# A change to a kernel

A Trainium2 kernel in raw Bass. Each change is traced through the code before it is run; then its result is given, and at the end why.

## The inputs

From the reference program:

~~~python
D_MODEL = 1024
BATCH = 1
SEQ = 512
DEPTH = 2
N_MIXERS = 2
MIX_WIDTH = D_MODEL
X_WIDTH = D_MODEL // 4
N_X_HEADS = 4
X_HEAD_DIM = X_WIDTH // N_X_HEADS
SEQ_MIX_WIDTH = MIX_WIDTH - X_WIDTH
LIN_HEAD_DIM = 128
N_LIN_HEADS = SEQ_MIX_WIDTH // LIN_HEAD_DIM
CONV_WIDTH = 4
CHUNK = 64
SB_HEAD_DIM = 64
N_SB_HEADS = SEQ_MIX_WIDTH // SB_HEAD_DIM
SB_BLOCK = 128
N_MEM = 256
D_FF = 4 * D_MODEL
EPS = 1e-6
N_A_LAYERS = (DEPTH + 1) // 2
N_B_LAYERS = DEPTH // 2
IN_A = 4 * SEQ_MIX_WIDTH + 2 * N_LIN_HEADS + X_WIDTH
IN_B = 3 * SEQ_MIX_WIDTH + X_WIDTH
DEPTH_2 = 1
MEM_LEN = 256
POOL_WIDTH = D_MODEL // 2
POOL_WINDOWS = (2, 4, 8, 16)
POOL_GROUPS = len(POOL_WINDOWS)
POOL_GROUP_WIDTH = POOL_WIDTH // POOL_GROUPS
DIFF_HEADS = 4
DIFF_HEAD_DIM = 64
DIFF_V_DIM = 2 * DIFF_HEAD_DIM
Q_WIDTH = DIFF_HEADS * 2 * DIFF_HEAD_DIM
ATTN_WIDTH = DIFF_HEADS * DIFF_V_DIM
MIX_WIDTH_2 = POOL_WIDTH + ATTN_WIDTH
Q_BLOCK = 128
ROPE_THETA = 10000.0
CROSS_HEADS = 4
NORM_EPS = 1e-6
def setup_inputs(seed=0):
    out = dict(first_inputs(seed))
    for name, value in second_inputs(seed + 1).items():
        if name != "x":
            out[name + "_2"] = value
    return out
def setup_inputs(seed=0):
    import zlib
    import numpy as np
    out = dict(_drawn_inputs(seed))
    spreads = {}
    factors = {'mem_norm': 3.485,
     'dt_bias_a': 8.0,
     'g_mix_2': 8.0,
     'pool_scale_2': 8.0,
     'lambda_q1_2': 8.0,
     'lambda_k1_2': 8.0,
     'lambda_q2_2': 4.113,
     'lambda_k2_2': 8.0,
     'g_subln_2': 34.511,
     'g_cross_2': 8.0,
     'g_mem_2': 8.0,
     'g_mlp_2': 16.411,
     'g_final_2': 8.03}
    for name, (base, spread) in spreads.items():
        noise = np.random.default_rng([zlib.crc32(name.encode()), seed]).standard_normal(out[name].shape)
        drawn = base * np.exp(spread * noise) if base else spread * noise
        out[name] = jnp.asarray(drawn.astype(out[name].dtype))
    for name, factor in factors.items():
        out[name] = (out[name] * factor).astype(out[name].dtype)
    return out
~~~

## The kernel

This version passes the check below. Parts that the changes do not touch are left out, as marked.

~~~python
import numpy as np
import concourse.bass as bass
from concourse import mybir
from contextlib import ExitStack
F32 = mybir.dt.float32
F32R = mybir.dt.float32r
ALU = mybir.AluOpType
ACT = mybir.ActivationFunctionType
AX = mybir.AxisListType
P = 128
S = 512
D = 1024
KD = D // P
NB = S // P
# ... lines 15 to 39 left out
RING = len(KIND)
EMPTIED = {k: [2 * KIND[:u].count(k) for u in range(RING + 1)] for k in ("act", "dve")}
SPLITS = ["mem", "A.in", "A.mix", "A.mlp", "B.in", "B.mix", "B.mlp", "C.in", "mem2", "C.mix", "C.cross", "C.att", "C.mlp"]
SUMS = ["mem", "A.in", "A.post", "A.mlp", "A.post2", "B.in", "B.post", "B.mlp", "B.post2", "C.in", "mem2",
        "C.cross", "C.mlp", "final"]
PARAMS = [("mem_norm", KD), ("pre_mix0", KD), ("pre_mix1", KD), ("post_mix0", KD), ("post_mix1", KD),
          ("pre_mlp0", KD), ("pre_mlp1", KD), ("post_mlp0", KD), ("post_mlp1", KD),
          ("g_mix", KD), ("g_cross", KD), ("g_mem", KD), ("g_mlp", KD), ("g_final", KD),
# ... lines 48 to 53 left out
NPAR = _at
# ... lines 55 to 62 left out
SB_WID = [512, 384, 256, 128]
SB_ALL = 1280
DF_OFF = [896, 1024, 512, 0]
DF_WID = [128, 256, 384, 512]
# ... lines 67 to 77 stand in the diff
turned0 turned1
keys_in keys_x key_hi key_lo key_mm ck
"""
def program(nc, ws, xt_in, memt_in, memt2_in, par_in, con_in, rope_in, rcnt_in, out):
    ctx = ExitStack()
    with ctx:
        def sb(name, shape, dt=F32, scope=ctx, align=32):
            return scope.enter_context(nc.sbuf_tensor(name, shape, dt, align_bytes=align))
        sems = {}
# ... lines 87 to 90 left out
        RSC = sb("RSC", [P, NB])
# ... lines 92 to 94 left out
        MST = sb("MST", [P, 2, 4, NB])
        BG = sb("BG", [P, 12, NB])
        SC = sb("SC", [P, H_LIN, 8, NB])
# ... lines 98 to 110 left out
        XT = sb("XT", [P, KD, S])
# ... lines 112 to 114 left out
        Y = sb("Y", [P, KD, S])
        SQ = sb("SQ", [P, 4, S])
        SQA = sb("SQA", [P, S])
        RS = sb("RS", [P, S])
# ... lines 119 to 125 left out
        PS = ctx.enter_context(nc.psum_tensor("PS", [P, 8, 512], F32))
# ... lines 127 to 129 left out
        def par(name, i=0, n=1):
            return PAR[:, PCOL[name] + i:PCOL[name] + i + n]
# ... lines 132 to 177 left out
        with ExitStack() as sc:
# ... lines 179 to 183 left out
            COSIN = sb("COSIN", [P, 2, S], scope=sc)
            PA = sb("PA", [P, 2, 16 + S], scope=sc)
            LAM = sb("LAM", [P, 8], scope=sc)
            DST = sb("DST", [P, 5, 4 * NB], scope=sc)
# ... lines 188 to 205 left out
        SUM0, SUM1, COEF, RI0, RMSD = (DST[:, i, :] for i in range(5))
# ... lines 207 to 265 left out
        def emptied(kind, u, j, i=None, step=0):
            return lin(EMPTIED[kind][u] + j + 1, 2 * step, i)
        def early_bank(u, t):
            return PS[:, 7 * t if u == 0 else u, (0 if u == 0 else t * UC):(UC if u == 0 else (t + 1) * UC)]
        SQ_BASE = {name: 8 * n for n, name in enumerate(SUMS)}
        ADDS = [6 if name in ("A.post", "A.post2", "B.post", "B.post2", "final") else 7 for name in SUMS]
# ... lines 272 to 277 left out
        def bcast_done(n):
            return NORMS.index(n) + 1
        def copies_done(n):
            return sum(1 for x in NORMS[:bcast_done(n)] if x not in POSTS)
        def split_done(q, k):
            return 8 * SPLITS.index(q) + k + 1
        def added(m):
            return ADD_BASE[m // 8] + max(m % 8, 1)
        def mlp_tiles(L):
            return (UPH, UPL, HH, HL) if L == 2 else (HH, HL, UPH, UPL)
        def head_bank(h):
# ... lines 289 to 294 stand in the diff
        GATE_PLACES = {"scores": 0, "turn": 8, "weigh": 12, "every": 5}
        VALUE_PLACES = {"scores": 1, "turn": 16, "weigh": 24, "every": 10}
        STICK_PLACE = 62
        def value_bank(p):
# ... lines 299 to 308 left out
        def _(sp):
            for k in range(0, KD, 2):
                sp.dma_start(STG[0][:, k:k + 2, :].rearrange("p k n -> p (k n)"),
                             ws[0, :, k * UC:(k + 2) * UC]).then_inc(sems[f"first{k // 2}"], 16)
            sp.dma_start(STG[1][:, :, :].rearrange("p k n -> p (k n)"), ws[1]).then_inc(sems["load1"], 16)
            sp.wait_ge(sems["lo"], 1)
            sp.dma_start(STG[0][:, :, :].rearrange("p k n -> p (k n)"), ws[2]).then_inc(sems["load0"], 16)
            sp.dma_start(XT[:, 0:4, :], xt_in[:, 0:4, :]).then_inc(sems["x_in0"], 16)
            sp.dma_start(CON[:, :], con_in).then_inc(sems["const_in"], 16)
            sp.wait_ge(sems["lo"], 2)
            sp.dma_start(STG[1][:, :, :].rearrange("p k n -> p (k n)"), ws[3]).then_inc(sems["load1"], 16)
            sp.dma_start(XT[:, 4:8, :], xt_in[:, 4:8, :]).then_inc(sems["x_in1"], 16)
            sp.dma_start(PAR[:, P:NPAR], par_in[:, P:NPAR]).then_inc(sems["par_in"], 16)
            for first, end, skip in ((2, KEYS // 2, 0), (KEYS // 2, RING // 2, KEY_UNITS)):
                with sp.Fori(first, end) as i:
                    for j in range(2):
                        sp.wait_ge(sems["lo"], lin(j - 1, 2, i))
# ... lines 326 to 333 stand in the diff
        def _(pool):
            pool.memset(EPST[:, :], EPS).then_inc(sems["eps"], 1)
            pool.memset(ONE1[:, :], 1.0).then_inc(sems["eps"], 1)
            for e in range(2):
                pool.memset(CONV_IN[e][:, 0:3], 0.0).then_inc(sems["cb_zero"], 1)
            def sum_squares(name, n=S):
                base = SQ_BASE[name]
                a0 = ADD_BASE[SUMS.index(name)]
                for k in range(1, ADDS[SUMS.index(name)] + 1):
                    pool.wait_ge(sems["sq"], base + k + 1)
                    if k == 1:
                        if a0:
                            pool.wait_ge(sems["ss"], SUMS.index(name))
                        pool.tensor_tensor(SQA[:, 0:n], SQ[:, base % 4, 0:n], SQ[:, (base + 1) % 4, 0:n],
                                           ALU.add).then_inc(sems["sqa"], 1)
                    else:
                        pool.wait_ge(sems["sqa"], a0 + k - 1)
                        pool.tensor_tensor(SQA[:, 0:n], SQA[:, 0:n], SQ[:, (base + k) % 4, 0:n],
                                           ALU.add).then_inc(sems["sqa"], 1)
# ... lines 353 to 360 left out
            def zero_y(L):
                pool.wait_ge(sems["x_new"], 16 * L + 8)
                pool.memset(Y[:, :, :], 0.0).then_inc(sems["y_zero"], 1)
# ... lines 364 to 415 left out
            pool.dma_start(COSIN[:, :, :], rope_in).then_inc(sems["rope_in"], 16)
            sum_squares("C.in")
            pool.wait_ge(sems["x_new"], 32)
            pool.dma_start(RCNT, rcnt_in).then_inc(sems["rcnt_in"], 16)
            for t in range(8):
                pool.wait_ge(sems["emptied_dve"], emptied("dve", R0["C.qk"] + t // 2, t % 2))
                if t == 2:
# ... lines 423 to 429 stand in the diff
            sum_squares("mem2", MEM)
            pool.wait_ge(sems["ck"], 4)
            pool.wait_ge(sems["rs"], copies_done("mem2"))
            for r in range(KEY_UNITS):
                keys = CK[:, 2 * r:2 * r + 2, :]
                pool.tensor_tensor(keys, keys, RS2[:, :].unsqueeze(1).to_broadcast([P, 2, MEM]), ALU.mult).then_inc(sems["ck"], 1)
# ... lines 436 to 441 stand in the diff
            def mm(o, l, r, start, stop, **kw):
                return pe.matmul(o, l, r, start=start, stop=stop, **kw)
            def sum_tokens(name, nt=NB):
                m = SQ_BASE[name] + KD - 1
                alone = ADDS[SUMS.index(name)] == KD - 1
                pe.wait_ge(sems["sqa"], ADD_BASE[sums_done(name)])
                before = [x for x in NORMS if SUMS.index(x) < SUMS.index(name)]
                copied = sum(1 for x in before if x not in POSTS)
                if copied:
                    pe.wait_ge(sems["rs"], copied)
                if before and before[-1] in POSTS:
                    pe.wait_ge(sems["y_scaled"], 8 * POSTS.index(before[-1]) + KD)
                for b in range(nt):
                    last = mm(PS[:, 4, b:b + 1], blk(SQA[:, :], b), con("ones")[:, 0:1], b == 0, alone,
                              skip_group_check=True)
                if not alone:
                    pe.wait_ge(sems["sq"], m + 1)
                    for b in range(nt):
# ... lines 460 to 469 stand in the diff
                    kind = KIND[u - 2]
                    pe.wait_ge(sems[f"emptied_{kind}"], emptied(kind, u - 2, j, i, step))
            def product(u, i, step, xh, xl, split=None, between=None, tiles=2, ready="hl", halfway=None, beside=None,
# ... lines 473 to 599 left out
                        pe.wait_ge(sems["emptied_dve"], emptied("dve", R0["B.qk"] + 5, 0))
                    elif t % 2 == 0 and p < 3:
                        pe.wait_ge(sems["emptied_dve"], emptied("dve", R0["B.memq"], p - 1))
# ... lines 603 to 658 left out
                        pe.wait_ge(sems["emptied_dve"], emptied("dve", R0["C.cq"] + (2 if h == 0 else 3), 1))
# ... lines 660 to 695 left out
                        pe.wait_ge(sems["emptied_dve"], emptied("dve", R0[name] + r, j))
# ... lines 697 to 702 left out
            def mlp(L):
                name = "ABC"[L] + ".mlp"
                ub = R0[name]
# ... lines 706 to 784 left out
                        pe.wait_ge(sems["d_exp"], n + 1)
# ... lines 786 to 829 left out
                        pe.wait_ge(sems["rk"], n + 1)
# ... lines 831 to 850 left out
                            pe.wait_ge(sems["qd"], 3 * g + 3)
# ... lines 852 to 865 left out
                        pe.wait_ge(sems["qd"], 1)
                        decay_of_queries(2, 6)
                    if lv == 2:
                        pe.wait_ge(sems["qd"], 2)
                        key_rows(0, 7)
                        pe.wait_ge(sems["qd"], 3)
# ... lines 872 to 875 left out
                        pe.wait_ge(sems["rk"], 1)
# ... lines 877 to 880 left out
                        pe.wait_ge(sems["rk"], 2)
# ... lines 882 to 884 left out
                        pe.wait_ge(sems["qd"], 4)
                        decay_of_queries(5, 6)
                        pe.wait_ge(sems["qd"], 5)
                        norm_sums(0, 7)
                    if lv == 2:
                        pe.wait_ge(sems["qd"], 6)
                        key_rows(3, 6)
                        pe.wait_ge(sems["ow"], 1)
                        value_rows_of(3, 7)
                    if lv == 3:
                        pe.wait_ge(sems["rk"], 4)
# ... lines 896 to 901 left out
                        pe.wait_ge(sems["rk"], 5)
# ... lines 903 to 908 left out
                        pe.wait_ge(sems["rk"], 6)
                        norm_rows(2, 6)
                pe.wait_ge(sems["emptied_dve"], emptied("dve", R0["A.gate"] + 2, 1))
# ... lines 912 to 944 left out
            def stick_scores(n):
# ... lines 946 to 948 left out
                elif n == 1:
                    pe.wait_ge(sems["emptied_act"], emptied("act", R0["B.v"] + 2, 1))
# ... lines 951 to 997 left out
            def layer_c_mixer():
                def scores(h):
                    if h:
                        pe.wait_ge(sems["df_exp"], 8 * h)
                    for c, b in ((0, 1), (1, 3), (0, 3), (1, 2), (0, 2), (1, 0), (0, 0), (1, 1)):
# ... lines 1003 to 1006 left out
                        if b == 1:
                            last.then_inc(sems["df_s" if c else "df_b"], 1)
                def pooled(g):
                    pe.wait_ge(sems["pool_z"], g + 1)
                    if g >= 2:
                        pe.wait_ge(sems["mixed"], g - 1)
                    mm(PS[:, 6 + g % 2, :], par("w_pool", g * P, P), UT[:, g, 16:16 + S], True, True).then_inc(sems["pool_mm"], 1)
                def memory_part(r, t):
# ... lines 1015 to 1017 left out
                    if t == 0:
                        pe.wait_ge(sems["lo"], u + 1)
                        if r:
                            pe.wait_ge(sems["emptied_act"], emptied("act", u - 1, 1))
# ... lines 1022 to 1028 left out
                def turn(h, r):
# ... lines 1030 to 1032 left out
                    for j in ((0,), (1, 3), (2,))[r]:
                        for b in range(j, NB):
                            o = SB_OFF[j] + (b - j) * P - 512 * r
                            last = pe.transpose(PS[:, 7, o:o + P], DP0[h % 2][:, DF_OFF[b] + j * P:DF_OFF[b] + (j + 1) * P], I_)
                    last.then_inc(sems["df_tr"], 1)
                def apply(h, r):
                    pe.wait_ge(sems["df_at"], 3 * h + r + 1)
                    if h and r == 0:
                        pe.wait_ge(sems["df_sq"], h)
                    for j in ((0,), (1, 3), (2,))[r]:
                        last = mm(PS[:, 6, j * P:S], VC[:, h, j, :], DAT[:, SB_OFF[j]:SB_OFF[j] + SB_WID[j]], r == 0, r == 2,
# ... lines 1044 to 1050 stand in the diff
                scores(0)
                pooled(0)
                pooled(1)
                memory_part(0, 0)
# ... lines 1055 to 1071 left out
            def out_between_heads(u):
# ... lines 1073 to 1082 left out
                def head_sums(h):
                    pe.wait_ge(sems["df_sq"], h + 1)
                    for b in range(NB):
                        last = mm(PS[:, 7, NB * h + b:NB * h + b + 64], blk(SQ[:, h, :], b), con("ones")[:, 0:64], True, True)
                    if h == 3:
                        last.then_inc(sems["df_ss"], 1)
                def head_factors(h):
                    for b in range(NB):
                        last = mm(PS[:, 4 + h, b * P:(b + 1) * P], COEF[:, NB * h + b:NB * h + b + 1].to_broadcast([P, P]),
                                  I_, True, True)
                    last.then_inc(sems["df_bc"], 1)
                pe.wait_ge(sems["emptied_act"], emptied("act", R0["C.mem"] + 3, 1))
# ... lines 1095 to 1098 left out
                head_sums(0)
                tile_k(0)
                head_sums(1)
                head_sums(2)
# ... lines 1103 to 1109 stand in the diff
                head_factors(2)
                head_factors(3)
                for k in range(4, KD):
                    tile_k(k)
            def turn_keys(L):
                pe.wait_ge(sems["emptied_act"], emptied("act", R0["AB"[L] + ".mem"], 1))
                for f in range(2):
                    for t in range(MB):
                        last = pe.transpose(PS[:, 5 + L, f * MEM + t * P:f * MEM + (t + 1) * P], KR[L][:, t, f * P:(f + 1) * P], I_)
# ... lines 1119 to 1131 left out
            def beside_gate(n):
# ... lines 1133 to 1140 left out
                if n == 0:
                    pe.wait_ge(sems["emptied_dve"], emptied("dve", R0["A.bg"], 1))
# ... lines 1143 to 1155 left out
            memory_a = memory_beside(0, lambda h: MQ[(h % 2) * 64:(h % 2) * 64 + 64, h // 2, :],
                                     lambda h: KT_MEM[0][(h % 2) * 64:(h % 2) * 64 + 64, h // 2, :],
                                     lambda h, m: V_MEM[0][:, m, h * 64:h * 64 + 64], GATE_PLACES,
                                     lambda: pe.wait_ge(sems["emptied_dve"], emptied("dve", R0["A.memq"], 1)))
# ... lines 1160 to 1170 left out
            memory_b = memory_beside(1, lambda h: MQB[(h % 2) * 64:(h % 2) * 64 + 64, h // 2, :],
                                     lambda h: KT_MEM[1][(h % 2) * 64:(h % 2) * 64 + 64, h // 2, :],
                                     lambda h, m: V_MEM[1][:, m, h * 64:h * 64 + 64], VALUE_PLACES,
                                     lambda: pe.wait_ge(sems["emptied_dve"], emptied("dve", R0["B.memq"], 1)))
# ... lines 1175 to 1188 left out
            projection("C.gate", after=lambda r: (sum_tokens if r == 0 else spread_tokens)("mem2", MB) if r < 2 else None)
# ... lines 1190 to 1193 left out
            cross_attention(lambda h, c: CQ[:, 2 * h + c, :], lambda h, c: CK[:, KEY_AT[h] + c, :],
                            lambda h, c, m: CV[:, m, h * 256 + c * P:h * 256 + (c + 1) * P])
            pe.wait_ge(sems["hl"], split_done("C.att", 5))
            projection("C.co", split="C.att")
# ... lines 1198 to 1203 stand in the diff
                return act.activation(o, i, f, **kw)
            def split_hi(u, i=None, step=0):
                s = u % 2
# ... lines 1207 to 1209 left out
                A(WH[s][:, :, :], STG[s][:, :, :], ACT.Copy).then_inc(sems["hi"], 1)
            def split_hi_half(u, half):
# ... lines 1212 to 1216 left out
                A(WH[s][:, ks, :], STG[s][:, ks, :], ACT.Copy).then_inc(sems["hi" if half else "hi0"], 1)
            def square(name, k, src, n=S):
                m = SQ_BASE[name] + k
                if m >= 4 and (m - 4) % KD == KD - 1 and ADDS[(m - 4) // KD] < KD - 1:
                    act.wait_ge(sems["ss"], (m - 4) // KD + 1)
                elif m >= 4:
                    act.wait_ge(sems["sqa"], added(m - 4))
                A(SQ[:, m % 4, 0:n], src, ACT.Square).then_inc(sems["sq"], 1)
            def operand(q, sums, src, gain, ready, used=None, hh=HH, n=S, k0=0, k1=KD):
                if used is not None:
                    act.wait_ge(sems["tile"], 2 * used)
                for k in range(k0, k1):
                    ready(k)
                    A(hh[:, k, 0:n], src[:, k, 0:n], ACT.Copy, scale=par(gain, k)).then_inc(sems["hh"], 1)
                    square(sums, k, src[:, k, 0:n], n)
            def root(name, nt=NB):
# ... lines 1233 to 1240 stand in the diff
                    if post and u == R0[name] + NU[name] - 1:
                        evac(u, i, step, 0)
                        act.wait_ge(sems["tile"], 2 * u + 2)
# ... lines 1244 to 1248 left out
                        A(Y[:, KD - 1, :], bank, ACT.Copy).then_inc(sems["emptied_act"], 1)
# ... lines 1250 to 1265 left out
            def memory_unit(u, dst, norm=None):
# ... lines 1267 to 1270 left out
                for t in range(MB):
                    act.wait_ge(sems["tile"], 2 * u + t + 1)
                    A(dst(t), PS[:, 2 * (u % 2) + t, 0:UC], ACT.Copy, scale=RSC[:, t:t + 1]).then_inc(sems["emptied_act"], 1)
                if not norm:
                    split_hi(u + 2)
            def mlp(L):
                name = "ABC"[L] + ".mlp"
                sums = ("A.post2", "B.post2", "final")[L]
                ub = R0[name]
                uh = mlp_tiles(L)[2]
                def up(u, i, step, t, j, q):
                    act.wait_ge(sems["emptied_dve"], emptied("dve", u, j, i, step))
                    A(uh[:, t, :], RR[:, t % 2, :], ACT.Square).then_inc(sems["uh"], 1)
                for r in range(4):
                    if r == 0:
# ... lines 1286 to 1288 left out
                        if name not in PAIRED:
                            split_hi(ub + 2)
                        factor(name)
                    for j in range(2):
                        up(ub + r, None, 0, 2 * r + j, j, 0)
                    if r:
                        split_hi(ub + r + 2)
                with act.Fori(0, QUARTERS - 1) as q:
                    for r in range(4):
                        split_hi(ub + 4 + r + 2, q, 8)
                    for r in range(4):
                        for j in range(2):
                            up(ub + 8 + r, q, 8, 2 * r + j, j, q)
                        split_hi(ub + 8 + r + 2, q, 8)
                for r in range(4):
                    if r < 3 and ub + 28 + r + 2 < RING:
                        split_hi(ub + 28 + r + 2)
                    if r == 1 and L < 2:
# ... lines 1307 to 1317 stand in the diff
                    split_hi_half(ub + 33, 1)
            def key_weights(r):
                act.wait_ge(sems["keys_in"], 16 * (r + 1))
                A(KEY_WH[:, :, :], KEY_STG[r % 2][:, :, :], ACT.Copy).then_inc(sems["key_hi"], 1)
            def key_operand(L):
                def fn(r):
                    if r == 1:
                        act.wait_ge(sems["keys_x"], 16 * (L + 1))
                        for k in range(KD):
                            A(KXH[:, k, :], KEY_X[:, k, :], ACT.Copy, scale=par("g_mem", k)).then_inc(sems["key_hi"], 1)
                        key_weights(2 * L)
                return fn
            def key_tiles(r):
                act.wait_ge(sems["key_mm"], r + 1)
                A(CK[:, KEY_AT[r]:KEY_AT[r] + 2, :].rearrange("p f n -> p (f n)"), PS[:, 7, :], ACT.Copy).then_inc(sems["ck"], 1)
            def out_tile(name, sums):
                def evac(u, i, step, j):
# ... lines 1335 to 1338 left out
                    A(Y[:, k, :], bank, ACT.Copy).then_inc(sems["emptied_act"], 1)
# ... lines 1340 to 1350 left out
            def half_turned(a, i):
# ... lines 1352 to 1354 left out
                A(HALFT[i % 2], PS[:, MEM_BANKS[a][1], :], ACT.Copy).then_inc(sems["ma_pt"], 1)
            def half_result(a, i, dst):
# ... lines 1357 to 1359 left out
                A(blk(dst[:, i // 4, :], i // 2 % 2, MEM), PS[:, MEM_BANKS[a][1], 0:MEM], ACT.Copy).then_inc(sems["ma_out"], 1)
# ... lines 1361 to 1368 left out
            def cross_attention(scale):
                def soft(h):
# ... lines 1371 to 1374 left out
                    for b in range(NB):
                        A(PROB[e][:, b * MEM:(b + 1) * MEM], PSF[:, 2048 * e + b * MEM:2048 * e + (b + 1) * MEM], ACT.Exp,
                          scale=scale, bias=MST[:, e, 1, b:b + 1], accum_out=MST[:, e, 2, b:b + 1]).then_inc(sems["ma_exp"], 1)
                def turned(h):
# ... lines 1379 to 1382 left out
                    A(PROBT[e], PSF[:, head_bank(h) * 512:head_bank(h) * 512 + 1024], ACT.Copy).then_inc(sems["ma_pt"], 1)
# ... lines 1384 to 1399 left out
            def mix_hi(q, k, src):
                A(HH[:, k, :], src, ACT.Copy).then_inc(sems["hh"], 1)
            def delta_net():
                def decay(g):
                    for e in range(3):
# ... lines 1405 to 1410 left out
                        last.then_inc(sems["d_exp"], 1)
# ... lines 1412 to 1414 left out
                def values(n):
                    act.wait_ge(sems["vr_mm"], n + 1)
                    act.wait_ge(sems["sc_dve"], 23)
                    for b in range(NB):
                        last = A(blk(QKV[:, 12 + n, :], b), PS[:, value_place(n), b * P:(b + 1) * P], ACT.Copy,
                                 scale=SC[:, n, 2, b:b + 1])
# ... lines 1421 to 1447 left out
                    act.wait_ge(sems["ow"], g + 1)
# ... lines 1449 to 1539 left out
            act.dma_start(PAR[:, 0:P], par_in[:, 0:P]).then_inc(sems["gains_in"], 16)
# ... lines 1541 to 1544 left out
            act.wait_ge(sems["gains_in"], 16)
# ... lines 1546 to 1559 left out
            def memory_tiles(u, dst):
                for t in range(MB):
                    act.wait_ge(sems["tile"], 2 * u + 2)
                    A(dst[:, t, :], early_bank(u, t), ACT.Copy,
                      scale=RSC[:, t:t + 1]).then_inc(sems["emptied_act"], 1)
# ... lines 1565 to 1584 left out
            act.wait_ge(sems["par_in"], 16)
            def conv_tile(u, i, step, j):
                t = 2 * (u - R0["A.qkv"]) + j
                act.wait_ge(sems["emptied_dve"], emptied("dve", u, j, i, step))
# ... lines 1589 to 1660 left out
            act.wait_ge(sems["emptied_dve"], emptied("dve", R0["A.gate"] + 2, 1))
# ... lines 1662 to 1716 left out
                act.wait_ge(sems["emptied_dve"], emptied("dve", u, j))
# ... lines 1718 to 1725 left out
                    act.wait_ge(sems["bc"], bcast_done("mem2"))
                    A(RS2[:, :], PS[:, 4, 0:MEM], ACT.Copy).then_inc(sems["rs"], 1)
# ... lines 1728 to 1734 left out
                act.wait_ge(sems["df_nm"], 2 * h + 2)
# ... lines 1736 to 1739 left out
                    act.wait_ge(sems["df_tr"], 3 * h - 3)
# ... lines 1741 to 1745 left out
                act.wait_ge(sems["df_tr"], 3 * h + r + 1)
                if h and r == 0:
                    act.wait_ge(sems["df_o"], h)
# ... lines 1749 to 1761 left out
            for h in range(4):
# ... lines 1763 to 1771 left out
                act.wait_ge(sems["df_o"], h + 1)
                A(QC[:, h, :], PS[:, 6, :], ACT.Copy)
                A(SQ[:, h, :], PS[:, 6, :], ACT.Square).then_inc(sems["df_sq"], 1)
            split_hi(R0["C.out"] + 1)
            act.wait_ge(sems["df_w"], 2)
            A(RMSD, RMSD, ACT.Sqrt, scale=1.0 / P, bias=EPST[:, 0:1]).then_inc(sems["df_rt"], 1)
# ... lines 1778 to 1780 left out
            for r in range(NU["C.out"]):
                if r < 3:
                    split_hi(R0["C.out"] + r + 2)
                operand("C.cross", "C.cross", XT, "g_cross",
                        lambda k: act.wait_ge(sems["emptied_dve"], emptied("dve", R0["C.out"] + k // 2, k % 2)),
# ... lines 1786 to 1790 left out
            def stream_tile(u, i, step, j):
                k = 2 * (u - R0["C.co"]) + j
                operand("C.mlp", "C.mlp", XT, "g_mlp", lambda k: act.wait_ge(sems["emptied_dve"], emptied("dve", u, j)),
# ... lines 1794 to 1797 left out
        def _(dve):
            def stt(o, a, s_, b, op0, op1):
                return dve.scalar_tensor_tensor(out=o, in0=a, scalar=s_, in1=b, op0=op0, op1=op1)
            def tt(o, a, b, op):
                return dve.tensor_tensor(o, a, b, op)
# ... lines 1803 to 1811 left out
            def invert(name, nt=NB):
                dve.wait_ge(sems["sqrt"], sums_done(name))
                dve.reciprocal(RSC[:, 0:nt], RT[:, 0:nt]).then_inc(sems["rsc"], 1)
            def units(name, norm=None, evac=None, behind=None, post=False):
                def fn(u, i, step):
                    first = u == R0[name] and i is None
                    if norm and first:
# ... lines 1819 to 1824 left out
                        dve.wait_ge(sems["rs"], copies_done(norm))
# ... lines 1826 to 1834 left out
            def scaled_to(dst, name):
                def evac(u, i, step, j):
                    t = 2 * (u - R0[name]) + j
                    o = dst(t) if i is None else dst(i * (2 * step) + t)
                    tt(o, PS[:, 2 * (u % 2) + j, :], RS[:, :], ALU.mult).then_inc(sems["emptied_dve"], 1)
                return evac
            def add_to(dst, name):
                def evac(u, i, step, j):
                    k = 2 * (u - R0[name]) + j
                    tt(dst[:, k, :], dst[:, k, :], PS[:, 2 * (u % 2) + j, :], ALU.add).then_inc(sems["emptied_dve"], 1)
                return evac
            def mlp(L):
                name = "ABC"[L] + ".mlp"
                ub = R0[name]
                dst = XT if L == 2 else Y
                uh, ul = mlp_tiles(L)[2:]
                def up(u, i, step, t, j):
                    m = lin(32 * L + 8 * ((u - ub) // 8) + t, step, i)
                    bank = PS[:, 2 * (u % 2) + j, :]
                    dve.wait_ge(sems["tile"], lin(2 * u + j + 1, 2 * step, i))
                    stt(RR[:, t % 2, :], bank, 0.0, RS[:, :], ALU.max, ALU.mult).then_inc(sems["emptied_dve"], 1)
                    dve.wait_ge(sems["emptied_dve"], emptied("dve", u, j, i, step))
                    tt(RQ[:, t % 2, :], RR[:, t % 2, :], RR[:, t % 2, :], ALU.mult).then_inc(sems["rq"], 1)
                    dve.wait_ge(sems["rq"], m + 1)
                    dve.wait_ge(sems["uh"], m + 1)
# ... lines 1860 to 1865 stand in the diff
                        if name in PAIRED:
                            dve.wait_ge(sems["lo"], ub + 2)
                            split_lo(ub + 2)
                        invert(name)
                        if name not in PAIRED:
                            split_lo(ub + 2)
                        dve.wait_ge(sems["rs"], copies_done(name))
                    for j in range(2):
                        up(ub + r, None, 0, 2 * r + j, j)
                    if r:
                        split_lo(ub + r + 2)
                if L < 2:
                    dve.wait_ge(sems["y_zero"], L + 1)
                with dve.Fori(0, QUARTERS - 1) as q:
                    for r in range(4):
                        for j in range(2):
                            down(ub + 4 + r, q, 8, 2 * r + j, j)
                        split_lo(ub + 4 + r + 2, q, 8)
# ... lines 1884 to 1897 left out
            def key_operand(L):
                def fn(r):
                    if r == 1:
                        for k in range(KD):
                            dve.wait_ge(sems["key_hi"], keys_split(2 * L - 1) + k + 1)
# ... lines 1903 to 1906 left out
            def post_and_operand(post, gain, q, gain_in):
                invert(post)
                dve.wait_ge(sems["bc"], bcast_done(post))
                n = 8 * POSTS.index(post)
                def scaled(k):
                    if k in (0, KD - 1) and post in ("A.post", "B.post"):
                        dve.wait_ge(sems["emptied_act"], emptied("act", R0[post[0] + ".out"] + 3, k // (KD - 1)))
# ... lines 1914 to 1918 left out
                for k in range(KD):
                    dve.wait_ge(sems["y_scaled"], n + k + 1)
                    tt(XT[:, k, :], XT[:, k, :], PS[:, 5 + k % 2, :], ALU.add).then_inc(sems["x_new"], 1)
# ... lines 1922 to 1933 left out
            def half_normalise(a, i):
                e, n = i % 2, 8 * a + i
                dve.wait_ge(sems["ma_exp"], 2 * n + 2)
                dve.reciprocal(MST[:, e, 3, 0:2], MST[:, e, 2, 0:2]).then_inc(sems["ma_ri"], 1)
                dve.wait_ge(sems["ma_ri"], n + 1)
                p = HALF[e].rearrange("p (b m) -> p b m", b=2)
                tt(p, p, MST[:, e, 3, 0:2].unsqueeze(2).to_broadcast([P, 2, MEM]), ALU.mult).then_inc(sems["ma_p"], 1)
# ... lines 1941 to 1944 left out
            def cross_attention(scale):
                def top(h):
# ... lines 1947 to 1952 left out
                    dve.tensor_scalar(MST[:, e, 1, :], MST[:, e, 0, :], -scale, None, ALU.mult).then_inc(sems["ma_nm"], 1)
                def normalise(h):
# ... lines 1955 to 1957 left out
                    dve.reciprocal(MST[:, e, 3, :], MST[:, e, 2, :]).then_inc(sems["ma_ri"], 1)
# ... lines 1959 to 2010 left out
                    tt(QKV[:, n, :], QKV[:, n, :], PS[:, bank, :], ALU.mult).then_inc(sems["qd"], 1)
# ... lines 2012 to 2016 left out
                    tt(blocks(KDC[n % 3]), blocks(PS[:, bank, :]), per_block(SC[:, n, 6, :]), ALU.mult).then_inc(sems["rk"], 1)
# ... lines 2018 to 2021 left out
                       SC[:, 3 * g:3 * g + 3, 3, :], ALU.add).then_inc(sems["ow"], 1)
# ... lines 2023 to 2139 left out
                    tt(Y[:, t % 2, :], PS[:, 2 * (u % 2) + j, :], RS[:, :], ALU.mult).then_inc(sems["emptied_dve"], 1)
                return evac
            dve.wait_ge(sems["gains_in"], 16)
# ... lines 2143 to 2160 left out
            dve.wait_ge(sems["par_in"], 16)
# ... lines 2162 to 2166 left out
                tt(CONV_IN[j][:, 3:3 + S], PS[:, 2 * (u % 2) + j, :], RS[:, :], ALU.mult).then_inc(sems["emptied_dve"], 1)
# ... lines 2168 to 2183 left out
                    tt(BGT[0:12, :], PS[0:12, 2 * (u % 2), :], RS[0:12, :], ALU.mult).then_inc(sems["emptied_dve"], 2)
# ... lines 2185 to 2232 left out
            def gate_tile(u, i, step, j):
                t = 2 * (u - R0["A.gate"]) + j
                dve.wait_ge(sems["tile"], 2 * u + j + 1)
                tt(TMP[t // 3][t % 3][:, :], PS[:, 2 * (u % 2) + j, :], RS[:, :], ALU.mult).then_inc(sems["emptied_dve"], 1)
# ... lines 2237 to 2265 left out
            def qk_tile(u, i, step, j):
# ... lines 2267 to 2271 left out
                stt(o, PS[:, 2 * (u % 2) + j, :], 64 ** -0.5 if t < NT else 1.0, RS[:, :], ALU.mult, ALU.mult)\
                    .then_inc(sems["emptied_dve"], 1)
# ... lines 2274 to 2286 left out
            for n in range(2):
                dve.tensor_tensor_reduce(out=PA[:, n, 64:128], in0=par(("lq1", "lq2")[n], 0, 64), in1=par(("lk1", "lk2")[n], 0, 64),
                                         scale=1.0, scalar=0.0, op0=ALU.mult, op1=ALU.add, accum_out=LAM[:, n:n + 1])\
                    .then_inc(sems["lam"], 1)
            dve.memset(PA[:, :, 0:16], 0.0).then_inc(sems["pool_s"], 1)
            dve.memset(UT[:, :, 0:16], 0.0).then_inc(sems["pool_s"], 1)
            def pool_windows(g):
                before = 2 + sum(gg + 2 for gg in range(g))
                src = UT[:, g, :]
                if g == 0:
                    dve.wait_ge(sems["rcnt_in"], 16)
                    dve.wait_ge(sems["lam"], 2)
                    dve.wait_ge(sems["emptied_dve"], emptied("dve", R0["C.u"] + 1, 1))
                else:
                    dve.wait_ge(sems["pool_z"], g)
                for lv in range(g + 1):
                    dve.wait_ge(sems["pool_s"], before + lv)
                    dst = PA[:, lv % 2, :]
                    sh = 2 ** lv
                    tt(dst[:, 16:16 + S], src[:, 16:16 + S], src[:, 16 - sh:16 - sh + S], ALU.add).then_inc(sems["pool_s"], 1)
                    src = dst
                dve.wait_ge(sems["pool_s"], before + g + 1)
                z = PA[:, (g + 1) % 2, 16:16 + S]
                tt(z, src[:, 16:16 + S], RCNT[:, g, :], ALU.mult).then_inc(sems["pool_s"], 1)
                dve.wait_ge(sems["pool_s"], before + g + 2)
                tt(UT[:, g, 16:16 + S], z, UT[:, g, 16:16 + S], ALU.subtract).then_inc(sems["pool_z"], 1)
            def rope(t):
                x = (QC if t < 4 else KC)[:, t % 4, :]
                r = ROPED[t % 4]
                if t == 0:
# ... lines 2317 to 2324 stand in the diff
            def early_ropes(r):
                rope(2 * r)
                rope(2 * r + 1)
            units("C.v", evac=vstage("C.v"), behind=early_ropes)
# ... lines 2329 to 2339 left out
            dve.tensor_scalar(LAM[:, 5:6], LAM[:, 4:5], -LAM_INIT, None, ALU.add).then_inc(sems["lam"], 1)
            def top(h, c):
                dve.wait_ge(sems["df_s"], h + 1)
# ... lines 2343 to 2347 left out
                tt(three, three, con("causal_add").unsqueeze(1).to_broadcast([P, 3, P]), ALU.add).then_inc(sems["df_mask"], 1)
                tt(one, one, con("causal_add"), ALU.add).then_inc(sems["df_mask"], 1)
# ... lines 2350 to 2354 left out
                dve.tensor_scalar(DMX[:, c, 1, :], DMX[:, c, 0, :], -(64 ** -0.5), None, ALU.mult).then_inc(sems["df_nm"], 1)
            def pooled(g):
                dve.wait_ge(sems["pool_mm"], g + 1)
# ... lines 2358 to 2360 left out
            def difference(h):
                hb4 = slice(NB * h, NB * h + NB)
                dve.wait_ge(sems["df_exp"], 8 * h + 8)
                dve.reciprocal(COEF[:, hb4], SUM1[:, hb4]).then_inc(sems["df_ri"], 1)
                dve.wait_ge(sems["df_ri"], 2 * h + 1)
                stt(COEF[:, hb4], COEF[:, hb4], LAM[:, 5:6], SUM0[:, hb4], ALU.mult, ALU.mult).then_inc(sems["df_ri"], 1)
                dve.wait_ge(sems["df_ri"], 2 * h + 2)
                for b in range(NB):
                    o = slice(DF_OFF[b], DF_OFF[b] + DF_WID[b])
                    stt(DP0[h % 2][:, o], DP1[:, o], COEF[:, NB * h + b:NB * h + b + 1], DP0[h % 2][:, o], ALU.mult, ALU.add)\
# ... lines 2371 to 2380 left out
            difference(0)
            for h in range(4):
                if h < 3:
                    top(h + 1, 0)
# ... lines 2385 to 2399 stand in the diff
                    dve.wait_ge(sems["df_bc"], h + 1)
                    stt(QC[:, h, :], QC[:, h, :], par("g_subln"), PS[:, 4 + h, :], ALU.mult, ALU.mult).then_inc(sems["df_g"], 1)
                    dve.wait_ge(sems["df_g"], 2 * h + 1)
                    stt(GC_[:, 4 + h, :], QC[:, h, :], 1.0 - LAM_INIT, GC_[:, 4 + h, :], ALU.mult, ALU.mult)\
# ... lines 2404 to 2406 left out
            for r in range(NU["C.out"]):
                u = R0["C.out"] + r
                for j in range(2):
                    dve.wait_ge(sems["tile"], 2 * u + j + 1)
                    add_to(XT, "C.out")(u, None, 0, j)
                if r < 3:
                    split_lo(u + 2)
                operand_lo("C.cross", XT, "g_cross", UPH, UPL, k0=2 * r, k1=2 * r + 2)
# ... lines 2415 to 2418 left out
            def stream_lo(r):
                if r:
                    operand_lo("C.mlp", XT, "g_mlp", UPH, UPL, k0=2 * r - 2, k1=2 * r)
                if r == 3:
                    operand_lo("C.mlp", XT, "g_mlp", UPH, UPL, k0=6)
# ... lines 2424 to 2432 stand in the diff
    a = {k: np.asarray(v) for k, v in inputs.items()}
    f = np.float32
    def unit(w, c0, r0=0):
        return w[r0:r0 + D, c0:c0 + UC].reshape(KD, P, UC).transpose(1, 0, 2).reshape(P, KD * UC)
# ... lines 2437 to 2467 left out
    par = np.zeros((P, NPAR), f)
# ... lines 2469 to 2520 left out
~~~

## The check

Each version is built for the chip and then run in the instruction-level simulator with its race detector on. The run must end, and the outputs must be finite and agree with the reference within bounds. A version can fail by a data race, a semaphore race, a deadlock, NaN or inf, wrong values, a read of memory that it has not written, or a refusal by the build. The simulator fills memory that was never written with NaN and refuses most reads of bytes that still belong to an earlier tile.

## Change 1, to the kernel above

~~~diff
--- before.py
+++ after.py
@@ -67,11 +67,11 @@
 LAM_INIT = 0.8 - 0.6
 SEMAPHORES = """
 at bc bg bg_tr bt cb_zero const_in conv conv0 df_a df_at df_bc df_exp df_g df_mask df_max
-df_nm df_o df_r0 df_ri df_rs df_rt df_s df_sq df_ss df_tr df_w d_exp
+df_nm df_o x_half df_ri df_rs df_rt df_s df_sq df_ss df_tr df_w d_exp
 emptied_act emptied_dve eps first0 first1 first2 first3 gate_silu gated gc_mm hh hi hi0 hl kb kq_mm kr_mm kv_t kv_tr l2sq
 l2ss lam lam_act lo load0 load1 lo0 lt lv_p lv_x lv_y lv_yc ma_exp ma_max ma_nm ma_o ma_out ma_p
 ma_pt ma_ri ma_s ma_tr mem2_in mem_in0 mem_in1 mem_in2 mem_in3 mixed o_mm ob_mm late_in ors ort osq oss out_dma
-out_ready ow par_in gains_in pool_mm pool_s pool_z qd rcnt_in rk rope_cos rope_done rope_in
+out_ready ow par_in gains_in pool_mm pool_s pool_z qd rcnt_in rk out_pool rope_done rope_in
 df_b rows_in rows_tr rq rs rsc rv sb_a sb_az sb_cap sb_e sb_l sb_m sb_o sb_rc sb_sp sb_half sb_t sb_u sb_z
 sc_act sc_dve sc_k sc_ws spread sig silu sq sqa sqrt ss st tile t1 u_mm u_sb uh ul vn vr_mm xf zeroed vrow vtr w_sb
 x_in0 x_in1 x_new y_scaled y_zero
@@ -289,6 +289,8 @@
             return 4 * (h % 2) + (2 if h < 2 else 0)
         POSTS = ["A.post", "A.post2", "B.post", "B.post2"]
         KEY_FIRST = 2
+        POOL_TILES = 2
+        HALF_ROW = S // 2
         PAIRED = ("A.mlp", "B.qk", "B.mlp", "C.u")
         VIDX = {"C.v": 0}
         MEM_BANKS = ((4, 7), (3, 7))
@@ -326,8 +328,8 @@
                         sp.dma_start(STG[j][:, :, :].rearrange("p k n -> p (k n)"),
                                      ws[bass.ds(i * 2 + (j + skip), 1)].rearrange("a p n -> p (a n)"))\
                             .then_inc(sems[f"load{j}"], 16)
-            for k in range(KD):
-                sp.wait_ge(sems["out_ready"], k + 1)
+            for k in range(POOL_TILES, KD):
+                sp.wait_ge(sems["out_ready"], k - POOL_TILES + 1)
                 sp.dma_start(out[k * P:(k + 1) * P, :], Y[:, k, :]).then_inc(sems["out_dma"], 16)
             sp.wait_ge(sems["out_dma"], 16 * KD)
         @block.gpsimd
@@ -423,7 +425,7 @@
                     pool.wait_ge(sems["pool_z"], 4)
                     pool.dma_start(MX2, memt2_in).then_inc(sems["mem2_in"], 16)
                 if t >= 4:
-                    pool.wait_ge(sems["rope_done"], t - 3)
+                    pool.wait_ge(sems["rope_done"], 2 * t - 6)
                 x = (QC if t < 4 else KC)[:, t % 4, :]
                 for o in range(0, P, 32):
                     pool.dma_start(ROPED[t % 4][o:o + 32], x[(o ^ 32):(o ^ 32) + 32]).then_inc(sems[f"turned{t // 2 % 2}"], 16)
@@ -436,6 +438,9 @@
             sum_squares("C.cross")
             sum_squares("C.mlp")
             sum_squares("final")
+            pool.wait_ge(sems["rs"], copies_done("final"))
+            for k in range(POOL_TILES):
+                pool.tensor_tensor(Y[:, k, :], Y[:, k, :], RS[:, :], ALU.mult).then_inc(sems["out_pool"], 1)
         @block.tensor
         def _(pe):
             I_ = con("ident")
@@ -460,10 +465,10 @@
                         last = mm(PS[:, 4, b:b + 1], blk(SQ[:, m % 4, :], b), con("ones")[:, 0:1], False, True,
                                   skip_group_check=True)
                 last.then_inc(sems["ss"], 1)
-            def spread_tokens(name, nt=NB):
+            def spread_tokens(name, nt=NB, bank=4):
                 pe.wait_ge(sems["rsc"], sums_done(name))
                 for b in range(nt):
-                    last = mm(PS[:, 4, b * P:(b + 1) * P], RSC[:, b:b + 1].to_broadcast([P, P]), I_, True, True)
+                    last = mm(PS[:, bank, b * P:(b + 1) * P], RSC[:, b:b + 1].to_broadcast([P, P]), I_, True, True)
                 last.then_inc(sems["bc"], 1)
             def wait_bank(u, j, i=None, step=0):
                 if u >= 2:
@@ -1044,7 +1049,7 @@
                                   skip_group_check=True)
                     if r == 2:
                         last.then_inc(sems["df_o"], 1)
-                pe.wait_ge(sems["rope_done"], 8)
+                pe.wait_ge(sems["rope_done"], 16)
                 pe.wait_ge(sems["emptied_dve"], emptied("dve", R0["C.gate"] + 3, 1))
                 pe.wait_ge(sems["vrow"], 4)
                 pe.wait_ge(sems["rs"], copies_done("mem2"))
@@ -1103,7 +1108,7 @@
                 head_sums(3)
                 tile_k(1)
                 tile_k(2)
-                pe.wait_ge(sems["df_rs"], 3)
+                pe.wait_ge(sems["df_rs"], 4)
                 head_factors(0)
                 head_factors(1)
                 tile_k(3)
@@ -1198,6 +1203,7 @@
             mlp(2)
             sum_tokens("final")
             spread_tokens("final")
+            spread_tokens("final", bank=5)
         @block.scalar
         def _(act):
             def A(o, i, f, **kw):
@@ -1233,8 +1239,9 @@
                 act.wait_ge(sems["ss"], sums_done(name))
                 A(RT[:, 0:nt], PS[:, 4, 0:nt], ACT.Sqrt, scale=1.0 / D, bias=EPST[:, 0:1]).then_inc(sems["sqrt"], 1)
             def factor(name):
-                act.wait_ge(sems["bc"], bcast_done(name))
-                A(RS[:, :], PS[:, 4, :], ACT.Copy).then_inc(sems["rs"], 1)
+                last = int(name == "final")
+                act.wait_ge(sems["bc"], bcast_done(name) + last)
+                A(RS[:, :], PS[:, 4 + last, :], ACT.Copy).then_inc(sems["rs"], 1)
             def units(name, norm=None, evac=None, behind=None, post=None):
                 def fn(u, i, step):
                     first = u == R0[name] and i is None
@@ -1307,11 +1314,24 @@
                         act.wait_ge(sems["ul"], 32 * L + 32)
                         key_weights(2 * L + 1)
                     for k in (2 * r, 2 * r + 1):
+                        if L == 2 and k == KD - 1:
+                            act.wait_ge(sems["sqa"], added(SQ_BASE[sums] + k - 4))
+                            act.wait_ge(sems["x_half"], 1)
+                            A(SQ[:, (SQ_BASE[sums] + k) % 4, 0:HALF_ROW], XT[:, k, 0:HALF_ROW], ACT.Square)
+                            act.wait_ge(sems["emptied_dve"], emptied("dve", ub + 28 + r, k % 2))
+                            A(SQ[:, (SQ_BASE[sums] + k) % 4, HALF_ROW:S], XT[:, k, HALF_ROW:S], ACT.Square)\
+                                .then_inc(sems["sq"], 1)
+                            continue
                         act.wait_ge(sems["emptied_dve"], emptied("dve", ub + 28 + r, k % 2))
                         square(sums, k, (XT if L == 2 else Y)[:, k, :])
+                        if L == 2 and k < POOL_TILES:
+                            A(Y[:, k, :], XT[:, k, :], ACT.Copy, scale=par("g_final", k))
                 if L == 2:
                     root(sums)
                     factor(sums)
+                    for k in range(POOL_TILES):
+                        act.wait_ge(sems["out_pool"], k + 1)
+                        act.dma_start(out[k * P:(k + 1) * P, :], Y[:, k, :]).then_inc(sems["out_dma"], 16)
                 else:
                     split_hi_half(ub + 33, 0)
                     root(sums)
@@ -1860,6 +1880,12 @@
                     tt(ul[:, t, :], RQ[:, t % 2, :], uh[:, t, :].bitcast(F32), ALU.subtract).then_inc(sems["ul"], 1)
                 def down(u, i, step, t, j):
                     dve.wait_ge(sems["tile"], lin(2 * u + j + 1, 2 * step, i))
+                    if u == RING - 1 and j == 1:
+                        bank = PS[:, 2 * (u % 2) + j, :]
+                        tt(dst[:, t, 0:HALF_ROW], dst[:, t, 0:HALF_ROW], bank[:, 0:HALF_ROW], ALU.add).then_inc(sems["x_half"], 1)
+                        tt(dst[:, t, HALF_ROW:S], dst[:, t, HALF_ROW:S], bank[:, HALF_ROW:S], ALU.add)\
+                            .then_inc(sems["emptied_dve"], 1)
+                        return
                     tt(dst[:, t, :], dst[:, t, :], PS[:, 2 * (u % 2) + j, :], ALU.add).then_inc(sems["emptied_dve"], 1)
                 for r in range(4):
                     if r == 0:
@@ -2317,8 +2343,8 @@
                     dve.wait_ge(sems["rope_in"], 16)
                 dve.wait_ge(sems[f"turned{t // 2 % 2}"], 128 * (t // 4 + 1))
                 tt(r, r, COSIN[:, 1, :], ALU.mult)
-                tt(x, x, COSIN[:, 0, :], ALU.mult).then_inc(sems["rope_cos"], 1)
-                dve.wait_ge(sems["rope_cos"], t + 1)
+                tt(x, x, COSIN[:, 0, :], ALU.mult).then_inc(sems["rope_done"], 1)
+                dve.wait_ge(sems["rope_done"], 2 * t + 1)
                 tt(x, x, r, ALU.add).then_inc(sems["rope_done"], 1)
             units("C.u", norm="C.in", evac=scaled_to(lambda t: UT[:, t, 16:16 + S], "C.u"))
             units("C.qk", evac=scaled_to(lambda t: QC[:, t, :] if t < 4 else KC[:, t - 4, :], "C.qk"), behind=pool_windows)
@@ -2385,15 +2411,15 @@
                     top(h + 1, 1)
                     difference(h + 1)
                 split_lo(R0["C.mem"] + h + 2)
-            dve.reciprocal(RI0, SUM0).then_inc(sems["df_r0"], 1)
-            dve.wait_ge(sems["df_r0"], 1)
+            dve.reciprocal(RI0, SUM0).then_inc(sems["df_rs"], 1)
+            dve.wait_ge(sems["df_rs"], 1)
             dve.wait_ge(sems["df_ss"], 1)
             tt(RMSD, PS[:, 7, 0:4 * NB], RI0, ALU.mult).then_inc(sems["df_w"], 1)
             dve.wait_ge(sems["df_w"], 1)
             tt(RMSD, RMSD, RI0, ALU.mult).then_inc(sems["df_w"], 1)
             dve.wait_ge(sems["df_rt"], 1)
             dve.reciprocal(COEF, RMSD).then_inc(sems["df_rs"], 1)
-            dve.wait_ge(sems["df_rs"], 1)
+            dve.wait_ge(sems["df_rs"], 2)
             tt(COEF, COEF, RI0, ALU.mult).then_inc(sems["df_rs"], 2)
             for h in range(5):
                 if h < 4:
@@ -2424,9 +2450,9 @@
             units("C.co", evac=add_to(XT, "C.co"), behind=stream_lo)
             mlp(2)
             invert("final")
-            dve.wait_ge(sems["rs"], copies_done("final"))
-            for k in range(KD):
-                stt(Y[:, k, :], XT[:, k, :], par("g_final", k), RS[:, :], ALU.mult, ALU.mult).then_inc(sems["out_ready"], 1)
+            dve.wait_ge(sems["bc"], bcast_done("final"))
+            for k in range(POOL_TILES, KD):
+                stt(Y[:, k, :], XT[:, k, :], par("g_final", k), PS[:, 4, :], ALU.mult, ALU.mult).then_inc(sems["out_ready"], 1)
 def kernel(**inputs):
     import concourse.bacc as bacc
     from concourse.bass_utils import run_bass_kernel_spmd
~~~

### Trace

1. The hunks in order.
 - Semaphore list: `df_r0` and `rope_cos` go; `x_half` and `out_pool` come.
 - Constants `POOL_TILES = 2`, `HALF_ROW = 256`.
 - Sync queue: the output loop runs k = 2..7 with `out_ready` from 1; the final wait `out_dma` >= 128 stays.
 - Pool: the rope wait becomes `2 * t - 6`; two in-place multiplies of Y tiles 0, 1 by RS, incrementing `out_pool`.
 - PE: `spread_tokens` gains a bank; final spread into bank 4, then bank 5; `rope_done` 16; `df_rs` 4.
 - ACT: `factor("final")` reads bank 5 after one more `bc`; the last square is split into halves; Y tiles 0, 1 are pre-scaled from XT; two output DMAs.
 - DVE: the last `down` is split with `x_half`; rope counts merged; `df_r0` merged into `df_rs`; final output reads PSUM bank 4 for k = 2..7.

2. Rope counts. Per t, DVE increments `rope_done` twice: cos multiply to 2t+1, sum to 2t+2. Does Pool's `2 * t - 6` mean the sum of tile t-4? For t = 4: 2, the sum of rope(0). For t = 7: 8, the sum of rope(3). Old was t-3 sums, the same. PE's 16 is all eight sums. The DVE's own wait `2 * t + 1` needs the cos of t; all increments come from DVE. Can the sum of t-1 and the cos of t complete out of order? Both are on one engine in a strict FIFO queue, per the Trainium skill's PSUM page, and the previous wait of rope(t) follows the issue of sum t-1; the count 2t+1 needs all 2t+1 increments issued so far. The first multiply `tt(r, r, ...)` has no increment, as before; it precedes the cos multiply on the same queue, whose completion is waited. Closed.

3. `df_rs` counts. RI0 reciprocal raises it to 1; wait 1. The COEF reciprocal raises it to 2; wait 2. The multiply adds 2, giving 4. PE waits 4. Before: 1 then +2 gives 3. Is there a left-out reader of `df_rs` or `df_r0`? Lines between 1073 and 1109 are partly left out, but a leftover `df_r0` would show as a missing name; the printed lines show none. RI0 is read at `tt(RMSD, PS..., RI0)` after wait 1. Consistent.

4. Final sum. `SUMS.index("final")` is 13, `SQ_BASE` 104, ADDS 6. The last square is m = 111, slot 3; k = 7 sits in `ub + 28 + 3` = RING-1, j = 1 if C.mlp ends the ring. `square` would take m-4 = 107: (107) % 8 = 3, not 7, so it waits `added(107)`. The new line is `added(SQ_BASE[sums] + k - 4)` = `added(107)`, the same. The first half squares columns 0..255 without an increment; the second increments `sq`. ACT's queue is strict FIFO, and `sq` fires on the second's completion; does that cover the first's writes? Both are on ACT writing disjoint halves, in order; PE reads SQ slot 3 after `sq` >= 112. The design relies on one engine completing in order, as the kernel does elsewhere: `last.then_inc` after four A calls in `values`. Closed on the FIFO statement.

5. `x_half`. DVE `down(RING-1, j=1)`: first half add increments `x_half`, second increments `emptied_dve`. `down` for u == RING-1: u is an int for the last group, outside the loop; inside the loop u = ub+4+r is below it. For L = 0, 1 the layers' u never equals RING-1. ACT waits `x_half` 1, reads XT[:,7,0:256]; then `emptied_dve` for the full tile and reads the rest. Bank for u = RING-1 is shared between DVE only. The `tile` wait precedes both. The emptied count stays one per tile. Closed.

6. Y tiles 0, 1 as a scratch. For L = 2 ACT writes Y[:, k, :] for k = 0, 1 after `emptied_dve` for `ub + 28`. Who used Y last? In layer C, line 2139 has DVE writing `Y[:, t % 2, :]` in a units evac with `emptied_dve`, and readers in left-out lines; tiles 0 and 1 exactly. That evac comes just before DVE's main program. Any DVE accesses are in DVE order long before `emptied_dve` at the last group, which ACT waits on, and the wait is on DVE increments issued later. ACT's earlier accesses are covered by the same `emptied_dve` as far as DVE had waited for them. Pool's memset of Y (`zero_y`) was consumed by DVE through `y_zero`. `ADDS` and `zero_y(L)` run for L < 2 only, as DVE's wait is under `if L < 2`. Is Y aliased by scoped tiles? Y sits in the outer context, and here only views share its bytes. MX2 and RCNT are views of something left out: `pool.dma_start(RCNT, rcnt_in)` and `pool.dma_start(MX2, ...)` lack slices, so they may be views of Y; both are consumed before C.mlp in the data flow.

7. XT reads. The pre-scale reads XT[:, k] at k = 0, 1 for r = 0, after the same wait as the square. XT is written last by that `down` tile (last quarter). It computes XT * g_final; `scale=par("g_final", k)` is a [P,1] pointer, the form used in `operand`. DVE later does not write XT. Closed.

8. Does Pool see Y complete? Pool waits `rs` >= `copies_done("final")`, raised by ACT's `factor` after the Y copies in the same FIFO. The Y copies have no increment of their own; completion of the later RS copy implies theirs on a strict FIFO. Several instructions sit between. RS on ACT's queue: RS[:, :] overwritten while Pool or DVE read an older RS? DVE's old RS readers (`up` of mlp C) precede `invert("final")`, whose `rsc` leads to `bc`. Closed. Pool reads Y and RS, SBUF only, legal.

9. Banks 4 and 5 at the end. PE's first spread raises `bc` to `bcast_done("final")` = N; the second to N+1. DVE waits `bc` >= N and reads bank 4; ACT waits N+1 and reads bank 5. PE writes bank 5 while DVE reads bank 4: different banks, no collision. Bank 4's earlier user: ACT's `root` reads PS[:,4,0:4] into RT, then `sqrt`, DVE `invert`, `rsc`, PE spread waits `rsc`. Ordered. Bank 5's previous user? Mlp C uses banks 0..3 from the `2 * (u % 2) + j` formula. Head factors used banks 4..7, read by DVE through `df_g`; cross attention uses `head_bank`, reading PSF 0/2048 and more up to bank 7, by ACT and DVE. Those precede C.co, whose split and tiles precede mlp(2), and PE's `rsc` wait for final transitively follows DVE and, through `sqrt`, ACT. Ordered.

10. Semaphore race on `bc`: does any wait for N get met ambiguously? PE alone increments it, in order; DVE's wait N is met by the first, ACT's by the second. `bcast_done` uses NORMS.index + 1; final is the last norm, so no later n shifts. Is RSC shared with anything? No writer after. Closed.

11. PSUM legality: DVE `stt` has in0 XT in SBUF, scalar PAR, in1 PS bank 4: one PSUM tensor input. Legal, the same form as `QC ... PS[:, 4 + h, :]`. DVE writes Y[:, 2..7].

12. Output DMAs. `out_dma`: six from sync, two from ACT, 8 * 16 = 128 = `16 * KD`. Do two queues incrementing one semaphore race? The only wait is the full total of 128, met only by all. ACT's DMA waits `out_pool` k+1 and reads Y[:, k]. Pool increments 1 and 2 in order; wait 1 could be met by tile 1's increment only if the eight cores misordered, but completion is of an instruction in FIFO order. ACT's `act.dma_start` is already used at line 1539. `out_ready`: sync waits 1..6 for k = 2..7; DVE increments six. Matches.

13. Deadlock: ACT at the end waits `out_pool`, Pool waits `rs`, ACT incremented it before. Pool's three `sum_squares` come first, "final" needs `sq`, all before. ACT's first-half square waits `added(107)` = `ADD_BASE[13] + 3`, Pool's add 3, needing `sq` of m = 107, k = 3. Fine.

14. Weighing. The riskiest access is Pool's read of Y[:, 0:2], written by ACT copies without an increment; the later RS copy in the same FIFO, waited through `rs`, closes it. The bank-5 write is closed by the `rsc` chain. The remaining doubt is left-out lines on Y and `df_rs`. The forecast is that the version passes.

Verdict before the run: it passes the check (chance of passing: 79 in 100).

### Result

The version passed the check. It also gave the right result on a Trainium2 chip.

## Why change 1 passed

A near version failed with a data race:

~~~text
RaceCondition: Single-core race (core 0)
WRITE(SQ) without proper synchronization with prior op READ(SQ) which is Pool instruction #194, but this WRITE is only synchronized with Pool instructions through #193.
Prior Instruction I-581 :  PL TensorTensor wait:S[sqa]>=89 out=[dt.float32@SQA_set:[[512, 128], [1, 512]]] in=[dt.float32@SQA_set:[[512, 128], [1, 512]], dt.float32@SQ_set+1536:[[2048, 128], [1, 512]]] op=AluOpType.add  update:S[sqa]++1
Current Instruction I-11299 : ACT Activation wait:S[x_half]>=1 out=[dt.float32@SQ_set+1536:[[2048, 128], [1, 256]]] in=[dt.float32@XT_set+3584:[[4096, 128], [1, 256]], 0, 1, 0] func=ActivationFunctionType.Square 
~~~

From that version to this one:

~~~diff
--- before.py
+++ after.py
@@ -1316,4 +1316,5 @@
                     for k in (2 * r, 2 * r + 1):
                         if L == 2 and k == KD - 1:
+                            act.wait_ge(sems["sqa"], added(SQ_BASE[sums] + k - 4))
                             act.wait_ge(sems["x_half"], 1)
                             A(SQ[:, (SQ_BASE[sums] + k) % 4, 0:HALF_ROW], XT[:, k, 0:HALF_ROW], ACT.Square)
~~~

The near version broke at the split last square. SQ has four slots. The final sum's base is 104, so tile k = 7 is m = 111 and writes slot 3. Pool's add number 3 of that sum reads the same slot for m = 107.

The helper `square` carries the wait for this, `act.wait_ge(sems["sqa"], added(m - 4))`; the split writes SQ without it. `act.wait_ge(sems["sqa"], added(SQ_BASE[sums] + k - 4))` puts it back: `added(107)` is `ADD_BASE[13] + 3`. The earlier entries of ADDS are nine 7s and four 6s, 87, so the wait is 90 if ADD_BASE, whose lines are left out, is their running sum.

The near version lacked only that line. Its message names the pair: Pool's TensorTensor I-581, `wait:S[sqa]>=89`, reading SQ at +1536, and ACT's I-11299, whose only wait is `S[x_half]>=1`, writing there. 1536 is 3 × 512, slot 3. The 89 equals `a0 + k - 1` for k = 3, so I-581 is add number 3, which the message counts as Pool's #194. The square of k = 6 waits `added(106)` = 89, which covers only #193.

`x_half` comes from DVE and says nothing about Pool's add number 3. The rule is in the message: a write must be ordered behind Pool's earlier read of those bytes.

The trace in hindsight. The forecast was right. Step 4 decided it: it found that the new line equals `added(107)`, the wait `square` would have made. Step 14 instead ranked Pool's read of Y as riskiest; the near run failed at SQ slot 3.

False steps. Step 5: "shared between DVE only"; PE writes that bank and DVE reads it, behind `tile`. Step 6: "`ADDS` and `zero_y(L)` run for L < 2 only"; `ADDS` is a list over all fourteen sums, "final" included, and only the use of `y_zero` is under `if L < 2`. Steps 6 and 12 also cite lines 2139 and 1539, which are left out; the quoted code stands at 2140 and 1540. Step 7: "DVE later does not write XT"; `down` still adds into XT tiles 2 to 7, though not again into tiles 0 and 1.

Step 3 took an unseen reader of `df_rs` as absent, step 6 guessed the views RCNT and MX2, and step 10 took "final" as last in NORMS. The run shows no failure from those points.

To carry over. When a helper's write into a rotating buffer is split by hand, check that the new code keeps the helper's wait on the slot's last reader; a wait on the new data's producer does not order that reader unless the producer is itself ordered behind it.
